# A change to a kernel

A Trainium2 kernel in raw Bass. Each change is traced through the code before it is run; then its result is given, and at the end why.

## The inputs

From the reference program:

~~~python
D_MODEL = 1024
BATCH = 1
SEQ = 512
DEPTH = 2
N_MIXERS = 2
N_MLA = (DEPTH + 1) // 2
N_HGRN = DEPTH // 2
MLA_HEADS = 8
MLA_Q_LORA = 512
MLA_KV_LORA = 256
MLA_NOPE = 128
MLA_ROPE = 64
MLA_V = 128
ROPE_BASE = 10000.0
ATTN_BLOCK = 128
HGRN_HEADS = 8
HGRN_DK = D_MODEL // HGRN_HEADS
HGRN_DV = D_MODEL // HGRN_HEADS
HGRN_CHUNK = 32
D_FF = 4 * D_MODEL
EPS = 1e-6
CHUNK = 64
Q_BLOCK = 128
A_HEADS = 8
A_LAT = 128
IDX_HEADS = 8
IDX_DIM = 64
TOPK_MAX = 256
A_Q_COLS = A_HEADS * A_LAT
A_IN_COLS = A_Q_COLS + A_LAT + IDX_HEADS * IDX_DIM + IDX_DIM + IDX_HEADS
B_HEADS = D_MODEL // 256
B_DK = D_MODEL // B_HEADS
B_DV = 2 * B_DK
B_IN_COLS = 2 * D_MODEL + 2 * (B_HEADS * B_DV)
D_FF_2 = 2816
CONV_W = 3
N_A = (DEPTH + N_MIXERS - 1) // N_MIXERS
N_B = DEPTH // N_MIXERS
_drawn_inputs = setup_inputs
def setup_inputs(seed=0):
    out = dict(first_inputs(seed))
    for name, value in second_inputs(seed + 1).items():
        if name != "x":
            out[name + "_2"] = value
    return out
def setup_inputs(seed=0):
    import zlib
    import numpy as np
    out = dict(_drawn_inputs(seed))
    spreads = {}
    factors = {'hgrn_lb_logits': 7.977,
     'norm_mix_g_2': 3.666,
     'norm_ffn_g_2': 5.184,
     'a_q_g_2': 8.0,
     'a_k_g_2': 8.0,
     'a_iq_g_2': 8.0,
     'a_ik_g_2': 8.0,
     'b_out_g_2': 8.0,
     'f_conv_b_2': 8.0}
    for name, (base, spread) in spreads.items():
        noise = np.random.default_rng([zlib.crc32(name.encode()), seed]).standard_normal(out[name].shape)
        drawn = base * np.exp(spread * noise) if base else spread * noise
        out[name] = __import__('jax').numpy.asarray(drawn.astype(out[name].dtype))
    for name, factor in factors.items():
        out[name] = (out[name] * factor).astype(out[name].dtype)
    return out
~~~

## The kernel

This version passes the check below. Parts that the changes do not touch are left out, as marked.

~~~python
from contextlib import ExitStack
import numpy as np
import concourse.bass as bass
from concourse import mybir
F32 = mybir.dt.float32
F32R = mybir.dt.float32r
I32 = mybir.dt.int32
ALU = mybir.AluOpType
ACT = mybir.ActivationFunctionType
P = 128
T = 512
TB = T // P
D = 1024
DC = D // P
RING = 4
# ... lines 16 to 22 left out
HG_HEADS, HG_CHUNK = 8, 32
HG_N = T // HG_CHUNK
HG_G = P // HG_CHUNK
DSA_HEADS, DSA_LAT, IDX_HEADS, IDX_DIM = 8, 128, 8, 64
# ... lines 27 to 67 left out
class Signal:
    def __init__(self, sem, per=1, credit=0):
        self.sem, self.per, self.credit = sem, per, credit
    def at(self, j, i=0):
        return self.sem, i * self.per + (j + 1 + self.credit)
class Slab:
    def __init__(self, kc, units, parts, across=False):
        self.kc, self.units, self.parts, self.across = kc, units, parts, across
        self.loads = len(parts(0))
class Stage:
    def __init__(self, before, turns, slabs):
        self.turns, self.slabs = turns, slabs
        self.per = sum(s.units for s in slabs)
        assert turns == 1 or (self.per % RING == 0 and len(slabs) % 2 == 0)
        self.base = before.end if before else 0
        self.end = self.base + turns * self.per
        self.slab_base = before.slab_end if before else 0
        self.slab_end = self.slab_base + turns * len(slabs)
        self.loads_base = before.loads_end if before else [0, 0]
        self.loads_per = [0, 0]
        self.first, at = [], 0
        self.loaded_at = []
        for q, s in enumerate(slabs):
            self.first.append(at)
            at += s.units
            self.loads_per[self.slot(q)] += s.loads
            self.loaded_at.append(self.loads_per[self.slot(q)])
        self.loads_end = [b + turns * n for b, n in zip(self.loads_base, self.loads_per)]
        self.before_last = before.slabs[-1].units if before else 0
# ... lines 97 to 112 left out
        last = min(self.before_last, self.slabs[-1].units) if self.turns > 1 else self.before_last
        return i * self.per + self.base - last
def turns(eng, n, body):
# ... lines 116 to 127 left out
def program(nc, x, positions, norm_gains, mla_w_in, mla_q_norm, mla_kv_norm, mla_w_uq, mla_w_ukv, mla_w_o, hgrn_w_in,
# ... lines 129 to 131 left out
    with ExitStack() as ctx:
# ... lines 133 to 136 left out
        def signal(name, per=1, credit=0):
            return Signal(sem(name), per, credit)
# ... lines 139 to 141 left out
        def shared(name, per=1, turns=1):
            s, used = shared_sems.get(name) or (sem(name), 0)
            shared_sems[name] = s, used + per * turns
            return Signal(s, per, used)
        def tile(t, c, width=T):
            return t[:, bass.ds(c * width, width)]
# ... lines 148 to 154 left out
        F = sb("F", 20 * T)
# ... lines 156 to 159 left out
        ident, ones, ones_half = tab["ident"], tab["ones"], tab["ones_half"]
        inv_freq, rope_sign, eps = (tab["small"][:, k:k + 1] for k in range(3))
# ... lines 162 to 170 left out
        iqk_gain = sb("iqk_gain", 1)
# ... lines 172 to 175 left out
        sq = [tile(F, 0), tile(F, 1)]
        log_ms, rstd = tile(F, 2), tile(F, 3)
        tmp = [tile(F, 4), tile(F, 5)]
        psum = [ctx.enter_context(nc.psum_tensor(f"proj{b}", [P, T], F32)) for b in range(RING)]
        aux = [ctx.enter_context(nc.psum_tensor(f"aux{b}", [P, T], F32)) for b in range(4)]
# ... lines 181 to 184 left out
        at = 0
# ... lines 186 to 199 left out
        for name, src in (("dsa_iq", a_iq_g_2), ("dsa_ik", a_ik_g_2)):
# ... lines 201 to 262 left out
        KEYS = (3, 4, 9, 10)
# ... lines 264 to 320 left out
        bank_free = [sem(f"bank_free{b}") for b in range(RING)]
        def raw_view(slot, s):
            if s.across:
                return raw[slot][:, 0:s.kc * T].rearrange("p (k n) -> p k n", k=s.kc)
# ... lines 325 to 327 left out
        FIRST_TABLES = ("small", "ident", "ones")
        FIRST_IN, TABLES_IN = 16 * (1 + len(FIRST_TABLES)), 16 * (len(TABLE_WIDTH) - len(FIRST_TABLES) + 1)
        stored = sem("stored")
        turned = signal("turned")
        x_turned, h_ready = signal("x_turned"), signal("h_ready")
        sq_ready, sq_used = signal("sq_ready"), signal("sq_used")
        log_ready, rstd_ready = signal("log_ready"), signal("rstd_ready")
        setup = signal("setup")
        lb_exp = signal("lb_exp")
        setup_lb_diff = (sem("lb_diff"), 1)
        def log_and_exp(act):
            act.preload_act_table_set("natural_log_exp_and_others")
        class Norm:
            squares = groups_done = 0
            def __init__(self, chunks, turns=1, groups=1, matrix=ones, size=None, bank=aux[0]):
                self.chunks, self.per, self.gper = chunks, chunks * groups, groups
                self.matrix, self.bank, self.size = matrix, bank, size or chunks * P
                self.base, self.gbase = Norm.squares, Norm.groups_done
                Norm.squares += turns * self.per
                Norm.groups_done += turns * groups
            def square(self, act, src, c, g=0, i=0):
                m, n = self.base + g * self.chunks + c, len(sq)
                before = m - n + 1 if c >= n else m - c
                if before > 0:
                    act.wait_ge(sq_used.sem, i * self.per + before)
                act.activation(sq[c % n], src, ACT.Square).then_inc(sq_ready.sem, 1)
            def sum(self, pe, c, g=0, i=0):
                m = self.base + g * self.chunks + c
                if c == 0 and self.gbase + g > 0:
                    pe.wait_ge(log_ready.sem, i * self.gper + self.gbase + g)
                pe.wait_ge(sq_ready.sem, i * self.per + m + 1)
                pe.matmul(self.bank[:], self.matrix[:], sq[c % len(sq)], start=c == 0,
                          stop=c == self.chunks - 1).then_inc(sq_used.sem, 1)
            def sum_tokens(self, pe, c, column, groups):
                m, n = self.base + c, groups.shape[1]
                if c == 0:
                    pe.wait_ge(log_ready.sem, self.gbase)
                pe.wait_ge(sq_ready.sem, m + 1)
                for t in range(0, T, 32):
                    k, there = column(t // P), slice(t % P, t % P + 32)
                    last = pe.matmul(self.bank[there, k:k + n], sq[c % 2][:, t:t + 32], groups, start=True, stop=True)
                last.then_inc(sq_used.sem, 1)
            def root(self, act, g=0, i=0, users=None, to=rstd):
                n = self.gbase + g
                if n > 0:
                    act.wait_ge(rstd_ready.sem, i * self.gper + n)
                act.wait_ge(sq_used.sem, i * self.per + self.base + (g + 1) * self.chunks)
                act.activation(log_ms, self.bank[:], ACT.Ln, bias=eps, scale=1.0 / self.size).then_inc(log_ready.sem, 1)
                act.wait_ge(log_ready.sem, i * self.gper + n + 1)
                if users is not None:
                    act.wait_ge(*users)
                act.activation(to, log_ms, ACT.Exp, scale=-0.5).then_inc(rstd_ready.sem, 1)
            def ready(self, g=0, i=0):
                return rstd_ready.sem, i * self.gper + self.gbase + g + 1
        class AddedNorm(Norm):
            def __init__(self, chunks, total, tiles=None, load=False):
                super().__init__(chunks)
                self.total, self.running, self.tiles, self.load = total, aux[1][:], tiles or sq, load
            def square(self, act, src, c):
                n = len(self.tiles)
                if c == 0 and self.tiles is sq and self.load:
                    log_and_exp(act)
                if self.base > 0 and c == 0:
                    act.wait_ge(sq_used.sem, self.base)
                if c > n:
                    act.wait_ge(sq_used.sem, self.base + c - n)
                act.activation(self.tiles[c % n] if c else self.running, src, ACT.Square).then_inc(sq_ready.sem, 1)
                if c == self.chunks - 1 and self.tiles is not sq and self.load:
                    log_and_exp(act)
            def add(self, dve, c):
                dve.wait_ge(sq_ready.sem, self.base + c + 1)
                if c >= 2:
                    dve.wait_ge(sq_used.sem, self.base + c - 1)
                dve.tensor_tensor(self.running if c < self.chunks - 1 else self.total, self.running,
                                  self.tiles[c % len(self.tiles)], ALU.add).then_inc(sq_used.sem, 1)
            def sum(self, pe):
                if self.gbase > 0:
                    pe.wait_ge(log_ready.sem, self.gbase)
                pe.wait_ge(sq_used.sem, self.base + self.chunks - 1)
                pe.matmul(self.bank[:], ones[:], self.total, start=True, stop=True).then_inc(sq_used.sem, 1)
        class LastDirect(AddedNorm):
            def add(self, dve, c):
                dve.wait_ge(sq_ready.sem, self.base + c + 1)
                if c >= 2:
                    dve.wait_ge(sq_used.sem, self.base + c - 1)
                dve.tensor_tensor(self.running if c < self.chunks - 2 else self.total, self.running,
                                  self.tiles[c % len(self.tiles)], ALU.add).then_inc(sq_used.sem, 1)
            def sum(self, pe):
                if self.gbase > 0:
                    pe.wait_ge(log_ready.sem, self.gbase)
                pe.wait_ge(sq_used.sem, self.base + self.chunks - 2)
                pe.matmul(self.bank[:], ones[:], self.total, start=True, stop=False).then_inc(sq_used.sem, 1)
                pe.wait_ge(sq_ready.sem, self.base + self.chunks)
                pe.matmul(self.bank[:], ones[:], self.tiles[(self.chunks - 1) % len(self.tiles)], start=False,
                          stop=True).then_inc(sq_used.sem, 1)
        class RoundedSum(Norm):
            def __init__(self, turns, size, total, high, low, one):
                super().__init__(RET_DV // P, turns=turns, size=size)
                self.total, self.running = total, aux[1][:]
                self.high, self.low, self.one = high, low, one
                self.high_ready, self.low_ready = shared("sum_high", 1, turns), shared("sum_low", 1, turns)
            def square(self, act, src, c, i):
                if c == 0:
                    act.wait_ge(sq_used.sem, i * self.per + self.base)
                if c == 3:
                    act.wait_ge(sq_used.sem, i * self.per + self.base + 1)
                act.activation(sq[c % 2] if c else self.running, src, ACT.Square).then_inc(sq_ready.sem, 1)
            def add(self, dve, c, i, final):
                dve.wait_ge(sq_ready.sem, i * self.per + self.base + c + 1)
                if c >= 2:
                    dve.wait_ge(sq_used.sem, i * self.per + self.base + c - 1)
                dve.tensor_tensor(self.total if c == final else self.running, self.running, sq[c % 2],
                                  ALU.add).then_inc(sq_used.sem, 1)
            def round(self, act, i):
                act.wait_ge(sq_used.sem, i * self.per + self.base + 3)
                act.copy(self.high, self.total).then_inc(self.high_ready.sem, 1)
            def rest(self, dve, i):
                dve.wait_ge(*self.high_ready.at(0, i))
                dve.tensor_tensor(self.low, self.total, self.high.bitcast(F32), ALU.subtract).then_inc(self.low_ready.sem, 1)
            def sum(self, pe, i):
                pe.wait_ge(log_ready.sem, i * self.gper + self.gbase)
                pe.wait_ge(*self.low_ready.at(0, i))
                pe.matmul(self.bank[:], self.one, self.high, start=True, stop=False)
                pe.matmul(self.bank[:], self.one, self.low, start=False, stop=True).then_inc(sq_used.sem, 1)
            def sum_at_once(self, pe, i):
                pe.wait_ge(log_ready.sem, i * self.gper + self.gbase)
                pe.wait_ge(sq_used.sem, i * self.per + self.base + 2)
                pe.matmul(self.bank[:], ones[:], self.total, start=True, stop=False).then_inc(sq_used.sem, 1)
                pe.wait_ge(sq_ready.sem, i * self.per + self.base + 4)
                pe.matmul(self.bank[:], ones[:], sq[1], start=False, stop=True).then_inc(sq_used.sem, 1)
        class Split:
            def __init__(self, per, turns=1, tiles=tmp):
                self.whole, self.high, self.low = (shared(f"split_{k}", per, turns) for k in ("whole", "hi", "lo"))
                self.tiles = tiles
# ... lines 462 to 486 left out
        def unit(pe, st, j, kc, hi, lo, i=0, k0=0, ready=None):
            open_unit(pe, st, j, i)
            for k in range(kc):
                if ready:
                    pe.wait_ge(*ready(k))
# ... lines 492 to 508 left out
        def unit_pair(pe, st, j, kc, hi, lo, i, ready):
            for u in (j, j + 1):
                open_unit(pe, st, u, i)
                for k in range(kc - 1):
                    if u == j:
                        pe.wait_ge(*ready(k))
                    unit_chunk(pe, st, u, k, kc, hi, lo)
            pe.wait_ge(*ready(kc - 1))
# ... lines 517 to 525 left out
        class LateNorm:
            def __init__(self, gain_name, gain_at, total, tiles=None, load=False):
                self.norm = AddedNorm(DC, total, tiles, load)
                self.high, self.low = shared("late_hi", DC), shared("late_lo", DC)
                self.gain = (gain_name, gain_at)
            def column(self, c):
                return gain(self.gain[0], self.gain[1] + c)
            def act(self, act, h_at, to=rstd):
                for c in range(DC):
                    act.wait_ge(*h_at(c))
                    act.activation(tile(a_hi, c), tile(hT, c), ACT.Identity, bias=zero,
                                   scale=self.column(c)).then_inc(self.high.sem, 1)
# ... lines 538 to 559 left out
        class PostNorm:
            def __init__(self, gain_at, total, load=False):
                self.norm = LastDirect(DC, total, load=load)
                self.scaled, self.added = shared("post_scaled", DC), shared("post_added", DC)
                self.gain_at = gain_at
                self.rstd, self.scaled_in = aux[0][:], aux[3][:]
            def root(self, act):
                self.norm.root(act, to=self.rstd)
            def dve(self, dve, then=None):
                dve.wait_ge(*self.norm.ready())
# ... lines 570 to 573 left out
                        dve.scalar_tensor_tensor(self.scaled_in, tile(acc, c), gain("norm", self.gain_at + c), self.rstd,
                                                 ALU.mult, ALU.mult).then_inc(self.scaled.sem, 1)
# ... lines 576 to 579 left out
        class Attention:
            def __init__(self, heads, turns, scale, pr, pt, following, row_scale=None, chained=False):
                self.heads, self.scale, self.pr, self.pt, self.row_scale = heads, scale, pr, pt, row_scale
                self.following, self.chained = following, chained
                self.n = n = heads * TB
                s = lambda k: shared(f"attn_{k}", n, turns)
                self.scores, self.masked, self.exped, self.inverted, self.normed, self.turned, self.turned_out = (
                    s(k) for k in ("scores", "masked", "exped", "inverted", "normed", "turned", "turned_out"))
                self.biased = s("biased") if row_scale else self.masked
                self.out = shared("attn_out", heads, turns)
                self.out_hi = shared("attn_out_hi", heads, turns)
                self.out_lo = shared("attn_out_lo", heads, turns)
# ... lines 592 to 621 left out
            def dve(self, dve, i, bias, out_lo, out_hi):
                for s in range(self.n + 6):
                    if s < self.n:
                        w, r = self.keys(s), slice(s % RING, s % RING + 1)
                        dve.wait_ge(*self.scores.at(s, i))
                        plain_wait(dve, s % RING)
# ... lines 628 to 646 left out
            def act(self, act, i, out_hi):
                for s in range(self.n + 5):
# ... lines 649 to 653 left out
                    if s < self.n:
                        w, r = self.keys(s), slice(s % RING, s % RING + 1)
                        act.wait_ge(*self.biased.at(s, i))
                        act.activation(self.pr[s % RING][:, 0:w], self.pr[s % RING][:, 0:w], ACT.Exp,
                                       bias=(row_bias if self.row_scale else row_min)[:, r],
                                       scale=self.row_scale(s)[1] if self.row_scale else -1.0,
# ... lines 660 to 670 left out
        pre_mla = LateNorm("norm", 0, tile(F, 12), sq + [tmp[0]] + [tile(F, 8 + k) for k in range(4)], load=True)
# ... lines 672 to 690 left out
        class Mlp:
            def __init__(self, l):
                self.l, self.st = l, st_mlp[l]
                self.pre = LateNorm("norm", 32 * l + 16, tile(F, 8), [tile(F, 10 + k) for k in range(DC - 1)])
                self.split = Split(DC, self.st.turns)
                self.factor, self.factor_ready = tile(F, 6), shared("mlp_factor_ready")
                self.post = PostNorm(32 * l + 24, tile(F, 9))
                self.relu = [aux[2][:], aux[3][:]]
                self.square = [aux[0][:], aux[1][:]]
            def pe(self, pe):
                def block(i, first):
# ... lines 702 to 707 left out
                    for m in range(DC):
                        unit(pe, self.st, DC + m, DC, g_hi, g_lo, i,
                             ready=(lambda k: self.split.low.at(k, i)) if m == 0 else None)
# ... lines 711 to 714 left out
            def act(self, act, h_at):
                self.pre.act(act, h_at)
                act.activation(self.factor, log_ms, ACT.Exp, scale=-1.0).then_inc(self.factor_ready.sem, 1)
                def block(i):
                    for j in range(DC):
                        emptied(act, self.st, j, i)
                        self.split.free(act, j, i)
                        act.activation(self.square[j % 2], self.relu[j % 2],
                                       ACT.Square).then_inc(self.split.whole.sem, 1)
                        act.wait_ge(*self.split.whole.at(j, i))
                        act.copy(tile(g_hi, j), self.square[j % 2]).then_inc(self.split.high.sem, 1)
# ... lines 726 to 761 left out
        class OutProj:
            def __init__(self, st, hi, lo, post):
                self.st, self.hi, self.lo, self.post = st, hi, lo, post
# ... lines 765 to 769 left out
            def pe(self, pe, ready, begun=0):
                if begun:
                    pe.wait_ge(*ready(DC - 1))
# ... lines 773 to 791 left out
        pre_hg = LateNorm("norm", 32, tile(F, 7), [tile(F, 10 + k) for k in range(DC - 1)])
# ... lines 793 to 799 left out
        hg_state, hg_v, hg_kT, hg_a, hg_gate = tile(acc, 0, 4 * T), tile(acc, 4), tile(acc, 5), tile(acc, 6), tile(acc, 7)
        hg_f_ready, hg_k_ready, hg_logf_ready, hg_b_ready, hg_d_ready, hg_d2_ready = (
            signal(f"hg_{n}_ready") for n in ("f", "k", "logf", "b", "d", "d2"))
        hg_e_ready = signal("hg_e_ready", 4)
        hg_q_ready, hg_sig_ready, hg_gate_ready = (signal(f"hg_{n}_ready") for n in ("q", "sig", "gate"))
        hg_rel_ready, hg_dec_ready = signal("hg_rel_ready", 2), signal("hg_dec_ready", 2)
        hg_cleared = signal("hg_cleared")
        hg_scores, hg_masked = signal("hg_scores"), signal("hg_masked")
        hg_v_turned, hg_v_ready, hg_k_turned, hg_kT_ready = (
            signal(f"hg_{n}") for n in ("v_turned", "v_ready", "k_turned", "kT_ready"))
        hg_u, hg_state_ready = signal("hg_u"), signal("hg_state_ready", HG_N - 1)
        hg_o = signal("hg_o")
        hg_squares, hg_log, hg_rstd = r_square, r_log, r_col
        hg_ytok = tmp[1]
        hg_summed, hg_logged, hg_rooted, hg_scaled, hg_y_turned = (
            signal(f"hg_{n}") for n in ("summed", "logged", "rooted", "scaled", "y_turned"))
        first_halves, half_high = signal("first_halves"), signal("half_high")
        s_hg = Split(1, HG_HEADS)
        post_hg = PostNorm(40, tile(F, 7))
        out_hg = OutProj(st_hg_o, g_hi, g_lo, post_hg)
        mlp.append(Mlp(1))
        pre_dsa = LateNorm("mix", 0, tile(F, 14), [tile(F, 6 + k) for k in range(DC - 1)])
        dsa_factor = tile(F, 15)
        idx_q, idx_k = [tile(F, 6 + c) for c in range(4)], tile(F, 10)
        dsa_cT, dsa_kT, dsa_c = tile(F, 11), tile(F, 12), tile(F, 13)
        dsa_bias = [None, tmp[0], tile(F, 16), tile(F, 17)]
        idx_rel = [tile(F, 18), tile(F, 19), tile(acc, 6), tile(acc, 7)]
        wiT = tile(F, 16)
        IQ_UNIT, IK_UNIT, C_UNIT = (0, 1, 2, 4), 3, 5
        r_cols, wi_cols, iq_cols = (aux[3][:, k:k + n] for k, n in ((0, TB), (32, TB * IDX_HEADS), (64, TB * IDX_HEADS)))
        n_iq = Norm(3, size=IDX_DIM, bank=aux[3])
        n_ik = Norm(1, matrix=ones_half, size=IDX_DIM)
        n_iq_last = Norm(1, size=IDX_DIM, bank=aux[3])
        n_key = Norm(1, bank=aux[2])
        idx_ready, key_gained, key_ready = signal("idx_ready"), signal("key_gained"), signal("key_ready")
        c_turned, c_ready = signal("c_turned"), signal("c_ready")
        wi_ready, wi_scaled = signal("wi_ready"), signal("wi_scaled")
        r_sums, r_ready, r_factors = (signal(n) for n in ("r_sums", "r_ready", "r_factors"))
        rel_ready, rel_taken, rel_scaled, rel_first, rel_added = (
            signal(n) for n in ("rel_ready", "rel_taken", "rel_scaled", "rel_first", "rel_added"))
        dsa_bias_ready = signal("dsa_bias_ready")
        DSA_TURN = 4
        DSA_COLS = DSA_TURN * TB
        n_dq = Norm(DSA_TURN, groups=DSA_HEADS // DSA_TURN, size=DSA_LAT, bank=aux[2])
        q_ln_ready, q_rough_ready = (signal(f"q_{n}_ready", DSA_HEADS // DSA_TURN) for n in ("ln", "rough"))
        q_step = signal("q_step", 5)
        at_dsa = [Attention(DSA_TURN, 1, DSA_SCALE, [tile(F, k) for k in (10, 11, 18, 19)], sq, [st_dsa_o.bank(0)],
# ... lines 847 to 849 left out
        REL = [(b, h) for b in range(1, TB) for h in range(IDX_HEADS)]
        Q0 = 6
        REL_SPLIT = {9: 2, 11: 3}
        class Ffn:
            def __init__(self, l):
                self.l = l
                self.pre = LateNorm("ffn", DC * l, tile(F, 14), load=l == 1)
                self.u = [[tile(F, 6 + 2 * s + r) for r in range(2)] for s in range(2)]
                self.x = [[aux[2 * s + r][:] for r in range(2)] for s in range(2)]
                self.parts = []
                for k, (st, first, size) in enumerate(st_ffn[l]):
                    self.parts.append((st, first, size, Split(size, st.turns), shared("ffn_tap2", 2 * size, st.turns),
                                       shared("ffn_tap1", 2 * size, st.turns), shared("ffn_tap0", 2 * size, st.turns),
                                       shared("ffn_silu", size, st.turns)))
                self.last = st_ffn[l][-1]
            def h_at(self, c):
                st, _, size = self.last
# ... lines 867 to 881 left out
            def act(self, act, h_at):
                self.pre.act(act, h_at)
                l = self.l
                for st, first, size, split, tap2, tap1, tap0, silu in self.parts:
                    def block(i):
                        for j in range(size):
                            for s in range(2):
# ... lines 889 to 891 left out
                                act.activation(u, self.x[s][j % 2], ACT.Identity, bias=conv_col(l, 3, c),
                                               scale=conv_col(l, 2, c)).then_inc(tap2.sem, 1)
# ... lines 894 to 899 left out
            def dve(self, dve, then=None):
                dve.wait_ge(*self.pre.norm.ready())
                l = self.l
                for st, first, size, split, tap2, tap1, tap0, silu in self.parts:
                    def block(i):
# ... lines 905 to 908 left out
                        for j in range(size):
                            for s in range(2):
                                u, x, n = self.u[s][j % 2], self.x[s][j % 2], 2 * j + s
                                bank = arrived(dve, st, n, i)
                                dve.tensor_tensor(x, bank[:], rstd, ALU.mult).then_inc(*taken(st, n))
                                if s == 0 and j >= 1:
                                    rest(j - 1)
                                for k in (1, 0):
                                    back = 2 - k
                                    dve.wait_ge(*(tap2 if k else tap1).at(n, i))
                                    dve.scalar_tensor_tensor(
                                        u[:, back:T], x[:, 0:T - back], conv_col(l, k, i * DC + first + j + s * FF2C),
                                        u[:, back:T], ALU.mult, ALU.add).then_inc((tap1 if k else tap0).sem, 1)
# ... lines 922 to 926 left out
                        for m in range(DC):
                            bank = arrived(dve, st, 2 * size + m, i)
                            dve.tensor_tensor(tile(hT, m), bank[:], tile(hT, m),
                                              ALU.add).then_inc(*taken(st, 2 * size + m))
# ... lines 931 to 963 left out
        def _(sp):
# ... lines 965 to 967 left out
            def row_parts():
                for dst, src in row_loads:
                    sp.dma_start(dst, src).then_inc(rows_in, 16)
# ... lines 971 to 976 left out
            for st in stages:
                def load(i):
                    for q, s in enumerate(st.slabs):
# ... lines 980 to 986 left out
                        for c, n, src in s.parts(i):
                            sp.dma_start(v[:, :, c:c + n], src).then_inc(loaded[st.slot(q)], 16)
# ... lines 989 to 994 left out
        def _(pool):
            pool.wait_ge(first_in, FIRST_IN)
            def rel_sums(b):
                w = (b + 1) * P
                for h in range(IDX_HEADS):
                    r = (b - 1) * IDX_HEADS + h
                    pool.wait_ge(*rel_scaled.at(r - IDX_HEADS))
                    if h:
                        pool.wait_ge(*rel_added.at(r - IDX_HEADS - 1))
# ... lines 1004 to 1006 left out
            def key_scaled():
                pool.wait_ge(*key_gained.at(0))
                pool.wait_ge(*n_key.ready())
                pool.tensor_tensor(dsa_kT, dsa_kT, rstd, ALU.mult).then_inc(key_ready.sem, 1)
# ... lines 1011 to 1030 left out
            for st in stages:
                def split(i):
                    for q, s in enumerate(st.slabs):
                        pool.wait_ge(loaded[st.slot(q)], st.loaded(q, i))
                        v = raw_view(st.slot(q), s)
                        for m in range(s.units):
# ... lines 1037 to 1041 left out
                            elif st.base + j >= RING:
                                pool.wait_ge(unit_done, st.done(j - RING, i))
                            pool.tensor_tensor(pool_carrier[:], zero, zero, ALU.add)
                            kc = DC if s.across else s.kc
                            if s.across:
                                src = raw[st.slot(q)][:, m * DC * P:(m + 1) * DC * P].rearrange("p (k n) -> p k n", k=DC)
                            else:
                                src = v[:, :, m * P:m * P + P]
# ... lines 1050 to 1054 left out
                            if halves_apart:
# ... lines 1056 to 1058 left out
                                pool.wait_ge(unit_done, st.done(j - RING, i))
                            pool.tensor_scalar(hi[:, n:], src[:, n:], 1.0, 0.0, ALU.mult, ALU.add).then_inc(hi_split, 1)
# ... lines 1061 to 1075 left out
        def _(act):
# ... lines 1077 to 1080 left out
            def sine(k, dst, src):
                act.wait_ge(*angle_ready.at(k))
                act.activation(dst, src, ACT.Sin).then_inc(sin_ready.sem, 1)
# ... lines 1084 to 1095 left out
            act.activation(lb[:, DC:3 * DC], lb[:, DC:3 * DC], ACT.Exp).then_inc(lb_exp.sem, 1)
# ... lines 1097 to 1128 left out
            def hg_gates(i):
# ... lines 1130 to 1132 left out
                act.activation(hg_logf, hg_f, ACT.Ln).then_inc(hg_logf_ready.sem, 1)
                log_and_exp(act)
                act.wait_ge(*hg_d_ready.at(0, i))
                act.activation(hg_e[0], hg_d, ACT.Exp).then_inc(hg_e_ready.sem, 1)
                act.activation(hg_e[1], hg_d, ACT.Exp, scale=-1.0).then_inc(hg_e_ready.sem, 1)
                act.activation(hg_e[2], hg_b, ACT.Exp).then_inc(hg_e_ready.sem, 1)
                act.wait_ge(*hg_d2_ready.at(0, i))
                act.activation(hg_e[3], hg_d2, ACT.Exp).then_inc(hg_e_ready.sem, 1)
# ... lines 1141 to 1145 left out
            def hg_normed(i):
# ... lines 1147 to 1152 left out
                act.activation(hg_log[:], hg_squares[:], ACT.Ln, bias=eps, scale=1.0 / P).then_inc(hg_logged.sem, 1)
                act.wait_ge(*hg_logged.at(0, i))
                act.activation(hg_rstd[:], hg_log[:], ACT.Exp, scale=-0.5).then_inc(hg_rooted.sem, 1)
# ... lines 1156 to 1179 left out
            def iq_root(n, h0, h1):
                act.wait_ge(sq_used.sem, n.base + n.chunks)
                act.activation(by_head(iq_log[:], h0, h1), by_head(iq_cols, h0, h1), ACT.Ln, bias=eps,
                               scale=1.0 / IDX_DIM).then_inc(log_ready.sem, 1)
                act.wait_ge(log_ready.sem, n.gbase + 1)
                act.activation(by_head(iq_rstd[:], h0, h1), by_head(iq_log[:], h0, h1), ACT.Exp,
                               scale=-0.5).then_inc(rstd_ready.sem, 1)
            def rel_relu(r):
                w = (REL[r][0] + 1) * P
                if r >= IDX_HEADS + 4:
                    act.wait_ge(*rel_added.at(r - IDX_HEADS - 4))
                elif r >= 4:
                    act.wait_ge(*rel_first.at(r - 4))
                act.wait_ge(*rel_ready.at(r))
                act.activation(idx_rel[r % 4][:, 0:w], aux[r % 2][:, 0:w], ACT.Relu).then_inc(rel_taken.sem, 1)
            def rel_scale(r):
                b, h = REL[r]
                w, c = (b + 1) * P, b * IDX_HEADS + h
                if r == IDX_HEADS:
                    act.wait_ge(*wi_scaled.at(0))
                act.wait_ge(*rel_taken.at(r))
                act.activation(idx_rel[r % 4][:, 0:w], idx_rel[r % 4][:, 0:w], ACT.Identity, bias=zero,
                               scale=wi_tok[:, c:c + 1]).then_inc(rel_scaled.sem, 1)
            for g in range(3):
                emptied(act, st_dsa, IQ_UNIT[g])
                n_iq.square(act, idx_q[g], g)
                if g == 1:
                    act.wait_ge(*r_sums.at(0))
# ... lines 1208 to 1220 stand in the diff
            act.activation(r_col[:], r_log[:], ACT.Exp, scale=-0.5).then_inc(r_ready.sem, 1)
            act.wait_ge(*r_ready.at(2))
            act.activation(r_square[:], r_square[:], ACT.Identity, bias=zero, scale=1.0 / DSA_LAT).then_inc(r_factors.sem, 1)
            act.activation(r_col[:], r_col[:], ACT.Identity, bias=zero, scale=0.5).then_inc(r_factors.sem, 1)
            emptied(act, st_dsa, C_UNIT)
            n_key.square(act, dsa_cT, 0)
            act.activation(dsa_kT, dsa_cT, ACT.Identity, bias=zero, scale=qk_gain[:]).then_inc(key_gained.sem, 1)
            act_block = lambda t, g, b: t[:, g * DSA_COLS:(g + 1) * DSA_COLS].rearrange("p (c b) -> p c b", b=TB)[:, :, b:b + 1]
            def q_root(g):
                s = slice(g * DSA_COLS, (g + 1) * DSA_COLS)
                act.wait_ge(sq_used.sem, n_dq.base + (g + 1) * DSA_TURN)
                act.wait_ge(*r_factors.at(0))
                for b in range(TB):
                    last = act.activation(act_block(q_ms[:], g, b), act_block(aux[2], g, b), ACT.Identity, bias=eps,
                                          scale=r_square[:, b:b + 1])
                last.then_inc(log_ready.sem, 1)
                act.wait_ge(log_ready.sem, n_dq.gbase + g + 1)
                act.activation(q_log[:, s], q_ms[:, s], ACT.Ln).then_inc(q_ln_ready.sem, 1)
                act.wait_ge(*q_ln_ready.at(g))
                act.activation(q_rough[:, s], q_log[:, s], ACT.Exp, scale=-0.5).then_inc(q_rough_ready.sem, 1)
            def q_take(q):
                bank = arrived(act, st_dsa, Q0 + q)
                n_dq.square(act, bank[:], q % DSA_TURN, q // DSA_TURN)
                if q == 6:
                    act.wait_ge(*rel_added.at(len(REL) - IDX_HEADS - 1))
# ... lines 1246 to 1271 left out
            def ret_head(st, i, h, last):
                early = 2 if last else RV
                for b in range(ret_wide):
                    act.wait_ge(*ret_v_done.at(b, h))
                    act.activation(ret_v_hi[b], psum[st.bank(b)][:], ACT.Identity, bias=zero,
                                   scale=ret_cols[:, b:b + 1]).then_inc(ret_v_high.sem, 1)
# ... lines 1278 to 1306 left out
        def _(dve):
# ... lines 1308 to 1337 left out
            dve.wait_ge(*pre_mla.norm.ready())
# ... lines 1339 to 1364 left out
            def normed_c(n, gain_name, first, count_c):
                dve.wait_ge(*n.ready())
# ... lines 1367 to 1409 left out
            dve.wait_ge(*pre_hg.norm.ready())
# ... lines 1411 to 1480 left out
            mlp[1].dve(dve, pre_dsa)
            pre_dsa.adds(dve)
            dve.wait_ge(*pre_dsa.norm.ready())
            def dsa_take(g, dst):
                bank = arrived(dve, st_dsa, g)
                dve.tensor_tensor(dst, bank[:], dsa_factor, ALU.mult).then_inc(*taken(st_dsa, g))
            for g in range(3):
                dsa_take(IQ_UNIT[g], idx_q[g])
            bank = arrived(dve, st_dsa, IK_UNIT)
            for r in range(2):
                there = slice(r * IDX_DIM, (r + 1) * IDX_DIM)
# ... lines 1492 to 1500 stand in the diff
            dve.wait_ge(*wi_scaled.at(0))
            for h in range(IDX_HEADS):
                dve.wait_ge(*rel_taken.at(h))
                if h:
                    dve.wait_ge(*rel_first.at(h - 1))
                c = IDX_HEADS + h
                dve.scalar_tensor_tensor(dsa_bias[1][:, 0:2 * P], idx_rel[h % 4][:, 0:2 * P], wi_tok[:, c:c + 1],
                                         dsa_bias[1][:, 0:2 * P] if h else causal("admissible", 1), ALU.mult,
                                         ALU.add).then_inc(rel_first.sem, 1)
                if h == 5:
                    dsa_take(C_UNIT, dsa_cT)
            for b in range(1, TB):
                w = (b + 1) * P
                score = dsa_bias[b][:, 0:w]
                dve.wait_ge(*(rel_added.at((b - 1) * IDX_HEADS - 1) if b > 1 else rel_first.at(IDX_HEADS - 1)))
# ... lines 1516 to 1523 left out
            for g in range(DSA_HEADS // DSA_TURN):
                dve.wait_ge(*n_dq.ready(g))
# ... lines 1526 to 1535 left out
            dve.wait_ge(*pre_ret.norm.ready())
            for table in (ret_cos, ret_sin):
                dve.tensor_tensor(table[:], table[:], rstd, ALU.mult).then_inc(ret_factors.sem, 1)
            dve.tensor_copy(ret_factor[:], rstd).then_inc(ret_factors.sem, 1)
# ... lines 1540 to 1557 left out
            def ret_head(st, i, h, last):
# ... lines 1559 to 1600 left out
                dve.wait_ge(*n_ret.ready(0, h))
# ... lines 1602 to 1650 left out
            for k in range(2 * TB):
                dve.wait_ge(*out_turned.at(k))
                dve.tensor_copy(acc[:, k * T:k * T + T], aux[k % 4][:]).then_inc(out_ready.sem, 1)
        @block.tensor
        def _(pe):
# ... lines 1656 to 1681 left out
            def mla_heads(st, i):
# ... lines 1683 to 1693 left out
                for j in range(st.per):
# ... lines 1695 to 1702 left out
                    else:
                        unit(pe, st, j, MLA_KV // P, g_hi, g_lo, k0=MLA_Q // P,
                             ready=(lambda k: s_c.low.at(4 + k)) if j == KEYS[0] else None)
# ... lines 1706 to 1749 left out
            def hg_output(i):
# ... lines 1751 to 1754 left out
                for n in range(1, HG_N):
                    g, c = n // HG_G, n % HG_G
                    there = slice(c * HG_CHUNK, (c + 1) * HG_CHUNK)
# ... lines 1758 to 1808 left out
            hg_outer(HG_HEADS - 1)
            unit_chunk(pe, st_hg_o, 1, HG_HEADS - 2, DC, g_hi, g_lo)
            out_hg.early(pe, (2,))
            hg_output(HG_HEADS - 1)
            open_unit(pe, st_hg_o, 3, 0)
            for k in range(DC - 1):
                if k == DC - 3:
                    hg_turn(HG_HEADS - 1)
                unit_chunk(pe, st_hg_o, 3, k, DC, g_hi, g_lo)
            out_hg.pe(pe, hg_ready, 4)
# ... lines 1819 to 1826 stand in the diff
                    pe.wait_ge(log_ready.sem, n_dq.gbase + 1)
                n_dq.sum_tokens(pe, c, lambda b: c * TB + b, ones[:, 0:1])
            def rel_pair(r):
                b, h = REL[r]
                w = (b + 1) * P
                if r >= 2:
                    pe.wait_ge(*rel_taken.at(r - 1))
                for k in range(2):
                    rows = slice(k * IDX_DIM, (k + 1) * IDX_DIM)
                    pe.matmul(aux[k][:, 0:w], idx_q[h // 2][rows, b * P:b * P + P], idx_k[rows, 0:w],
# ... lines 1837 to 1843 stand in the diff
                        pe.transpose(wi_cols[:, b * IDX_HEADS:(b + 1) * IDX_HEADS],
# ... lines 1845 to 1863 stand in the diff
                unit_chunk(pe, st_dsa, Q0, k, DC, a_hi, a_lo)
                if k % 2:
                    rel_pair(IDX_HEADS + k - 1)
                if k == 4:
                    emptied(pe, st_dsa, C_UNIT)
                    turn_block(pe, aux[2], dsa_cT).then_inc(c_turned.sem, 1)
            open_unit(pe, st_dsa, Q0 + 1, 0)
            for k in range(DC):
                if k == 2:
                    pe.wait_ge(*c_ready.at(0))
                    n_key.sum(pe, 0)
                unit_chunk(pe, st_dsa, Q0 + 1, k, DC, a_hi, a_lo)
            q_sums(0)
            for q in (2, 3):
                open_unit(pe, st_dsa, Q0 + q, 0)
                for k in range(DC):
                    unit_chunk(pe, st_dsa, Q0 + q, k, DC, a_hi, a_lo)
                    if k % 4 == 3:
                        rel_pair(2 * IDX_HEADS + (q - 2) * (DC // 2) + k // 2 - 1)
# ... lines 1883 to 1905 left out
            for j in (2, 3):
                unit(pe, st_ret_qk, j, DC, a_hi, a_lo)
                if j == 2:
                    pe.wait_ge(*pre_ret.norm.ready())
# ... lines 1910 to 1971 left out
            def ret_out(st, j, i, h, paired=False):
                if paired:
                    unit_pair(pe, st, j, RV, g_hi, g_lo, i, lambda k: s_ret.low.at(k, h))
                for m in range(2 if paired else 0, DC):
                    unit(pe, st, j + m, RV, g_hi, g_lo, i,
                         ready=(lambda k: s_ret.low.at(k, h)) if m == 0 else None)
# ... lines 1978 to 2020 left out
~~~

## The check

Each version is built for the chip and then run in the instruction-level simulator with its race detector on. The run must end, and the outputs must be finite and agree with the reference within bounds. A version can fail by a data race, a semaphore race, a deadlock, NaN or inf, wrong values, a read of memory that it has not written, or a refusal by the build. The simulator fills memory that was never written with NaN and refuses most reads of bytes that still belong to an earlier tile. The race detector takes semaphore waits and drains, with what follows from them, as order. Queue order serves between TensorE's matmuls and transposes, except in the row-tile case below; on another engine it does not order a compute instruction's write after an earlier compute instruction's read, whatever the distance. It also counts as data races, when nothing orders them, two engines on one PSUM bank and 32-partition quadrant, reads included; two matmuls from different row tiles of one tiling mode into one bank and quadrant; and two Pool instructions in which different Q7 cores both read or both write the same 16 partitions, the cores being counted from each operand's start partition. A wait on an engine's compute instruction covers its earlier compute instructions. Most reads of SBUF or PSUM bytes last written under another tensor's name are refused, padding included.

## Change 1, to the kernel above

~~~diff
--- before.py
+++ after.py
@@ -1208,13 +1208,15 @@
                     act.activation(r_log[:], r_cols, ACT.Ln, bias=eps, scale=1.0 / D).then_inc(r_ready.sem, 1)
             emptied(act, st_dsa, IK_UNIT)
             n_ik.square(act, idx_k, 0)
+            n_ik.root(act)
             iq_root(n_iq, 0, 6)
             act.copy(wi_tok[:], wi_cols).then_inc(wi_ready.sem, 1)
-            n_ik.root(act)
+            for r in range(RING):
+                rel_relu(r)
             emptied(act, st_dsa, IQ_UNIT[3])
             n_iq_last.square(act, idx_q[3], 0)
             iq_root(n_iq_last, 6, 8)
-            for r in range(IDX_HEADS):
+            for r in range(RING, IDX_HEADS):
                 rel_relu(r)
             act.wait_ge(*r_ready.at(0))
             act.activation(r_square[:], r_log[:], ACT.Exp, scale=-1.0).then_inc(r_ready.sem, 1)
@@ -1492,9 +1494,9 @@
                 dve.tensor_tensor(idx_k[there, :], bank[0:IDX_DIM, :], dsa_factor[there, :], ALU.mult)
             dve.scalar_tensor_tensor(wiT[0:IDX_HEADS, :], bank[IDX_DIM:IDX_KW, :], IDX_SCALE, dsa_factor[0:IDX_HEADS, :],
                                      ALU.mult, ALU.mult).then_inc(*taken(st_dsa, IK_UNIT))
-            dsa_take(IQ_UNIT[3], idx_q[3])
             dve.wait_ge(*n_ik.ready())
             dve.scalar_tensor_tensor(idx_k, idx_k, iqk_gain[:], rstd, ALU.mult, ALU.mult).then_inc(idx_ready.sem, 1)
+            dsa_take(IQ_UNIT[3], idx_q[3])
             dve.wait_ge(*wi_ready.at(0))
             dve.wait_ge(*n_iq_last.ready())
             dve.tensor_tensor(wi_tok[:], wi_tok[:], iq_rstd[:], ALU.mult).then_inc(wi_scaled.sem, 1)
@@ -1819,8 +1821,9 @@
             mlp[1].pe(pe)
             units_together(pe, st_dsa, range(3), pre_dsa, 0)
             pre_dsa.sum_in_unit(pe, st_dsa, IK_UNIT, a_hi, a_lo)
-            for b in range(TB):
-                last = pe.matmul(r_cols[:, b:b + 1], pre_dsa.norm.total[:, b * P:b * P + P], ones[:, 0:1], start=True, stop=True)
+            for t in range(0, T, 32):
+                there = slice(t % P, t % P + 32)
+                last = pe.matmul(r_cols[there, t // P:t // P + 1], pre_dsa.norm.total[:, t:t + 32], ones[:, 0:1], start=True, stop=True)
             last.then_inc(r_sums.sem, 1)
             def q_sums(c):
                 if c == DSA_TURN:
@@ -1837,7 +1840,9 @@
                               start=True, stop=True).then_inc(rel_ready.sem, 1)
             open_unit(pe, st_dsa, IQ_UNIT[3], 0)
             for k in range(DC):
-                if k == 2:
+                if k == 4:
+                    n_ik.sum(pe, 0)
+                if k == 5:
                     pe.wait_ge(*r_ready.at(0))
                     emptied(pe, st_dsa, IK_UNIT)
                     for b in range(TB):
@@ -1845,19 +1850,21 @@
                                      wiT[0:IDX_HEADS, b * P:b * P + P], ident[0:IDX_HEADS, 0:IDX_HEADS])
                     for c in range(3):
                         n_iq.sum_tokens(pe, c, lambda b, c=c: 64 + b * IDX_HEADS + 2 * c, halves)
-                if k == 5:
-                    n_ik.sum(pe, 0)
                 unit_chunk(pe, st_dsa, IQ_UNIT[3], k, DC, a_hi, a_lo)
             open_unit(pe, st_dsa, C_UNIT, 0)
             for k in range(DC):
+                if k == 0:
+                    pe.wait_ge(*idx_ready.at(0))
+                    rel_pair(0)
+                if k == 2:
+                    rel_pair(2)
                 unit_chunk(pe, st_dsa, C_UNIT, k, DC, a_hi, a_lo)
                 if k == 2:
                     emptied(pe, st_dsa, IQ_UNIT[3])
                     pe.wait_ge(*wi_ready.at(0))
                     n_iq_last.sum_tokens(pe, 0, lambda b: 64 + b * IDX_HEADS + 6, halves)
-                    pe.wait_ge(*idx_ready.at(0))
-                if k >= 3 and k % 2:
-                    rel_pair(k - 3)
+                if k == 5:
+                    rel_pair(4)
             rel_pair(6)
             open_unit(pe, st_dsa, Q0, 0)
             for k in range(DC):
~~~

### Trace

1. The hunks in the diff's order.
- ACT: `n_ik.root(act)` moves ahead of `iq_root(n_iq, 0, 6)`. It touches `aux[0]`, `log_ms`, `rstd`, `log_ready`, `rstd_ready`. `rel_relu(0..3)` moves ahead of `emptied(act, st_dsa, IQ_UNIT[3])`; it touches `aux[0]`, `aux[1]`, `idx_rel`, `rel_taken`.
- DVE: `dsa_take(IQ_UNIT[3], idx_q[3])` moves behind the `idx_k` scaling. It touches unit 4's bank and `idx_ready`.
- PE: the `r_cols` matmuls become sixteen of 32 tokens instead of four of 128. They touch `aux[3]` columns 0 to 3 and `r_sums`.
- PE, unit `IQ_UNIT[3]`: `n_ik.sum` moves from k = 5 to k = 4; the `wiT` transposes and the three `n_iq.sum_tokens` move from k = 2 to k = 5.
- PE, unit `C_UNIT`: `rel_pair(0)` and the `idx_ready` wait go to k = 0, `rel_pair(2)` to k = 2, `rel_pair(4)` stands at k = 5.

2. The counters behind the moved norms come first. The objects are built in the order `n_iq = Norm(3, ...)`, `n_ik = Norm(1, ...)`, `n_iq_last`, `n_key`, and no hunk alters that. With `Norm.squares` at B and `Norm.groups_done` at G after `pre_dsa`:
- `n_iq`: base B, gbase G.
- `n_ik`: base B+3, gbase G+1.
- `n_iq_last`: base B+4, gbase G+2.
- `n_key`: base B+5, gbase G+3.
The semaphores `sq_ready`, `sq_used`, `log_ready` and `rstd_ready` are common to all norms, so every wait value fixes the service order `n_iq`, `n_ik`, `n_iq_last`.

3. The four `r_cols` matmuls. Old: block b put 128 tokens on 128 partitions of column b. New: t = 0 writes partitions 0:32 of column 0, t = 96 writes 96:128 of column 0, t = 128 writes 0:32 of column 1, t = 480 writes 96:128 of column 3. Token t still lands at partition t % 128, column t // 128, so the values are placed as before. Each output starts on a 32-partition boundary, which the Trainium skill's TensorE page requires of a column tile. The contraction still spans all 128 rows, so these are not different row tiles. Every matmul has `start=True` and nothing accumulates, so bits cleared over a quadrant cost nothing. The increment on the last matmul covers the earlier ones, since the skill states that matmuls complete in program order. This hunk closes clean.

4. PE in unit `IQ_UNIT[3]`. For k = 0 to 3 only chunks of the unit run. At k = 4 comes `n_ik.sum(pe, 0)`. In `sum`, c = 0 and `self.gbase + g` = G+1 > 0, so `pe.wait_ge(log_ready.sem, i * self.gper + self.gbase + g)` waits for G+1. Next it would wait for `sq_ready` at m+1 = B+4. Does anything raise `log_ready` to G+1 without the work at k = 5?

5. `log_ready` stands at G when `pre_dsa` has finished its root. The next printed increments on ACT are the Ln inside `n_ik.root`, and then the Ln inside `iq_root(n_iq, 0, 6)`. The Ln in `n_ik.root` waits for `sq_used` at B+3+1 = B+4, which includes the result of `n_ik.sum`, the very instruction held at k = 4. The Ln in `iq_root` waits for `n.base + n.chunks` = B+3, and in any case follows. Neither can run before PE passes k = 4, provided `sq_used` has no surplus.

6. Where does ACT stand at that time? It runs `n_iq.square(act, idx_q[g], g)` for g = 0, 1, 2. In `square`, n = len(sq) = 2.
- g = 0: m = B, c < n, before = m - c = B. This is met after `pre_dsa`'s sums.
- g = 1: m = B+1, before = B. Met.
- g = 2: m = B+2, c >= n, before = m - n + 1 = B+1.
The third square rewrites `sq[0]` and so waits until the first `n_iq` sum has consumed it. That increment comes from `last.then_inc(sq_used.sem, 1)` in `n_iq.sum_tokens` for c = 0, now at k = 5, behind `n_ik.sum` at k = 4.

7. Could a surplus of increments satisfy these waits? `root` and `iq_root` wait for `log_ready` at gbase + 1 right after their own increment, to order their Exp after their Ln. `sum` and `sum_tokens` likewise take the counts as exact. `sq_used` gets one per square in `sum` and `sum_tokens`; `AddedNorm` gives chunks - 1 adds plus one matmul, which is chunks. `LateNorm.act` and its root are partly left out, but the common totals would be loose everywhere if any norm gave more than it reserves, and every printed form gives exactly what it reserves. The counts stand.

8. The cycle is therefore as follows. PE at k = 4 waits for `log_ready` G+1. ACT, its only printed source, is at `n_iq.square` with g = 2 and waits for `sq_used` B+1. The `sq_used` increment is on PE at k = 5. PE issues its queue in order, and a wait on it holds what follows. Neither side moves.

9. Would the rest untie itself if the third square were let through? `n_ik.square` has m = B+3 and c = 0, so before = B+3: it waits for all three `n_iq` sums, again at k = 5. `sq_ready` at B+4, which `n_ik.sum` needs, comes only after that square. Then `n_ik.root` opens with `act.wait_ge(rstd_ready.sem, i * self.gper + n)`, n = G+1, and the increment to G+1 belongs to `iq_root(n_iq, 0, 6)`, now later on the same ACT queue. That is a second block, on ACT alone. The reordering contradicts the construction order in three places.

10. DVE. After the `idx_k` writes it waits for `n_ik.ready()`, which is `rstd_ready` at G+2. No root has run, so DVE stops there. `dsa_take(IQ_UNIT[3], ...)` now lies behind that wait, so unit 4's bank is not emptied either. DVE has no increment to offer to `log_ready` or `sq_used` that would free PE.

11. The relu and `rel_pair` moves, briefly. `rel_pair(0)` waits for `idx_ready`, which follows the reading of `aux[0]` by the root and of `rstd` by DVE. `rel_pair(2)` waits for `rel_taken.at(1)`, fed by ACT's `rel_relu(0..1)`; `rel_pair(4)` waits for `rel_taken.at(3)`, fed by the fourth early relu. ACT needs no `rel_first` for r < 4. These chains close by themselves, but are never reached.

12. Weighing. The `r_cols` rewrite is sound, and the early `rel_pair` calls are consistent. Deciding is the move of `n_ik` ahead of `n_iq` without a change in the order in which the two objects take their bases. The cyclic wait does not depend on timing: PE at `log_ready` G+1 and ACT at `sq_used` B+1 stop on every schedule, before any new access to `aux[0]` or `aux[1]` in the later hunks. The forecast is a deadlock in the first part of the sparse attention's index stage.

Verdict before the run: it deadlocks (chance of passing: 3 in 100).

### Result

The version deadlocked.

~~~text
DeadlockException: Deadlock detected!
simulate(): machine quiescent with 19 timeline(s) still parked — deadlock:
  core 0 I-12770: parked on SemWait { wait: SyncWait { sync_type: semaphore, id: 122, ant_name: Some("log_ready"), wait_mode: sem_ge_imm, wait_value: Some(12), wait_reg: None }, receive_overhead_ns: 12 }
  core 0 I-1598: parked on SemWait { wait: SyncWait { sync_type: semaphore, id: 104, ant_name: Some("unit_done"), wait_mode: sem_ge_imm, wait_value: Some(210), wait_reg: None }, receive_overhead_ns: 35 }
  core 0 I-355: parked on SemWait { wait: SyncWait { sync_type: semaphore, id: 103, ant_name: Some("lo_split"), wait_mode: sem_ge_imm, wait_value: Some(215), wait_reg: None }, receive_overhead_ns: 0 }
  core 0 I-3717: parked on SemWait { wait: SyncWait { sync_type: semaphore, id: 121, ant_name: Some("sq_used"), wait_mode: sem_ge_imm, wait_value: Some(79), wait_reg: None }, receive_overhead_ns: 8 }
[cut]
~~~

## Trying a fix

Step 8 found the cycle: `log_ready` 12 is G+1, awaited by PE; `sq_used` 79 is B+1, awaited by ACT; the list is cut. Step 9 adds two blocks. The repair must put `n_ik` first in construction and in ACT's squares, matching the new PE and root order.

~~~diff
--- before.py
+++ after.py
@@ -828,6 +828,6 @@
         IQ_UNIT, IK_UNIT, C_UNIT = (0, 1, 2, 4), 3, 5
         r_cols, wi_cols, iq_cols = (aux[3][:, k:k + n] for k, n in ((0, TB), (32, TB * IDX_HEADS), (64, TB * IDX_HEADS)))
+        n_ik = Norm(1, matrix=ones_half, size=IDX_DIM)
         n_iq = Norm(3, size=IDX_DIM, bank=aux[3])
-        n_ik = Norm(1, matrix=ones_half, size=IDX_DIM)
         n_iq_last = Norm(1, size=IDX_DIM, bank=aux[3])
         n_key = Norm(1, bank=aux[2])
@@ -1201,4 +1201,7 @@
                 act.activation(idx_rel[r % 4][:, 0:w], idx_rel[r % 4][:, 0:w], ACT.Identity, bias=zero,
                                scale=wi_tok[:, c:c + 1]).then_inc(rel_scaled.sem, 1)
+            emptied(act, st_dsa, IK_UNIT)
+            n_ik.square(act, idx_k, 0)
+            n_ik.root(act)
             for g in range(3):
                 emptied(act, st_dsa, IQ_UNIT[g])
@@ -1207,7 +1210,4 @@
                     act.wait_ge(*r_sums.at(0))
                     act.activation(r_log[:], r_cols, ACT.Ln, bias=eps, scale=1.0 / D).then_inc(r_ready.sem, 1)
-            emptied(act, st_dsa, IK_UNIT)
-            n_ik.square(act, idx_k, 0)
-            n_ik.root(act)
             iq_root(n_iq, 0, 6)
             act.copy(wi_tok[:], wi_cols).then_inc(wi_ready.sem, 1)
~~~

`n_ik` takes B and G, so PE at k = 4 needs only `log_ready` G and `sq_ready` B+1. Its root then supplies G+1 for `n_iq`, whose squares follow on ACT and whose sums stand at k = 5. `n_iq_last` and `n_key` keep their bases. The remaining risk is an earlier access, by `rel_relu` to `idx_rel` or by the root to `rstd`, whose former reader stands in left-out lines; the printed waits appear to cover both. Chance of passing: 84 in 100.

The patched version passed the check.

The run confirms that the patch cures the fault: construction, ACT's squares and roots, and PE's sums now take `n_ik` first. It was not run on a chip. In the patched order the `n_iq` squares and the `r_log` Ln follow the `IK_UNIT` take and `n_ik.root`. The cause's "The repair must put `n_ik` first" is false: serving `n_iq` first in sums and roots also ends this cycle. No hunk was tested alone.

## Why change 1 failed

The rule comes from the code: all `Norm` objects share `sq_ready`, `sq_used`, `log_ready` and `rstd_ready`, with bases taken in construction order, so each engine must serve them in that order. Before the change `n_iq.sum_tokens` at k = 2 preceded `n_ik.sum` at k = 5, and `iq_root` preceded `n_ik.root`.

A chip would hang too (not run): the Trainium skill's page on debugging hangs names unsatisfiable semaphore waits as a cause.

The trace in hindsight. The forecast was right, by the real cause; steps 4 to 6 decided it.
Step 9 is false in "in three places". It counts the sum's `log_ready` wait, the square's B+3 and the root's `rstd_ready` G+1. The root's `sq_used` wait for B+4 also needs the three `n_iq` sums, and its `log_ready` wait for G+2, right after its own Ln, also needs the Ln of `iq_root`, which is now later on ACT; so there are at least five.
Step 7 rested partly on left-out lines, as it said; the pass of the patched version, which keeps the shared counts, agrees with it. The second block of step 9 is absent there: `n_ik.root` waits for `rstd_ready` G. Steps 3 and 11 called the `r_cols` rewrite and the early `rel_pair` calls sound; the patched version keeps both.

To carry over. When a change reorders two users of one cumulative semaphore, compare the new order on each engine with the order in which the users took their bases. Check also whether a rotating buffer's reuse wait now depends on work placed behind the moved one.
